# A change to a kernel

A Trainium2 kernel in raw Bass. Each change is traced through the code before it is run; then its result is given, and at the end why.

## The inputs

From the reference program:

~~~python
D_MODEL = 1024
BATCH = 1
SEQ = 256
DEPTH = 2
DEC_BATCH = 1
DEC_SEQ = 256
PAST_LEN = 128
N_EVEN = (DEPTH + 1) // 2
N_ODD = DEPTH // 2
ALPHA = (2.0 * DEPTH) ** 0.25
BETA = (8.0 * DEPTH) ** -0.25
LN_EPS = 1e-5
D_FF = 2816
CONV_W = 4
CONV_PAD_LEFT = 2
ML_WIDTH = D_MODEL
ML_HEADS = 4
ML_DH = ML_WIDTH // ML_HEADS
ML_QKV_BLOCK = 4
ML_NBLK = ML_WIDTH // ML_QKV_BLOCK
ML_CHUNK = 128
LRU_WIDTH = D_MODEL
LRU_BLOCKS = 16
LRU_BDIM = LRU_WIDTH // LRU_BLOCKS
LRU_C = 8.0
HG_HEADS = 8
HG_DH = 128
HG_WIDTH = HG_HEADS * HG_DH
HG_CHUNK = 16
RET_HEADS = 4
RET_DK = 256
RET_DV = 256
RET_QK_WIDTH = RET_HEADS * RET_DK
RET_WIDTH = RET_HEADS * RET_DV
RET_CHUNK = 128
ROPE_BASE = 10000.0
EVEN_SIZES = [ML_WIDTH, ML_WIDTH, LRU_WIDTH, LRU_WIDTH]
ODD_SIZES = [HG_WIDTH] * 5 + [RET_QK_WIDTH, RET_QK_WIDTH, RET_WIDTH, RET_WIDTH]
EVEN_IN = sum(EVEN_SIZES)
ODD_IN = sum(ODD_SIZES)
kernel_name = 'hybrid_bidir_mlstm_rglru_hgrn2_retnet_encoder'
~~~

The reference program's inputs, by name, type and shape:

~~~text
x_prompt: float32 [1, 256, 1024]
x_sample: float32 [1, 256, 1024]
ffn_a_w_in: float32 [2, 1024, 5632]
ffn_a_w_out: float32 [2, 2816, 1024]
ffn_b_w_in: float32 [2, 1024, 5632]
ffn_b_w_out: float32 [2, 2816, 1024]
ln_g: float32 [2, 3, 1024]
ln_b: float32 [2, 3, 1024]
ev_w_in: float32 [1, 1024, 4096]
ev_w_out: float32 [1, 2048, 1024]
ml_conv_w: float32 [1, 4, 1024]
ml_conv_b: float32 [1, 1024]
ml_wq: float32 [1, 256, 4, 4]
ml_wk: float32 [1, 256, 4, 4]
ml_wv: float32 [1, 256, 4, 4]
ml_w_ig: float32 [1, 2, 3072, 4]
ml_b_ig: float32 [1, 2, 4]
ml_w_fg: float32 [1, 2, 3072, 4]
ml_b_fg: float32 [1, 2, 4]
ml_norm_g: float32 [1, 1024]
lru_conv_w: float32 [1, 4, 1024]
lru_conv_b: float32 [1, 1024]
lru_w_a: float32 [1, 2, 16, 64, 64]
lru_b_a: float32 [1, 2, 1024]
lru_w_x: float32 [1, 2, 16, 64, 64]
lru_b_x: float32 [1, 2, 1024]
lru_lambda: float32 [1, 2, 1024]
od_w_in: float32 [1, 1024, 9216]
od_w_out: float32 [1, 2048, 1024]
hg_lb_logits: float32 [2, 1024]
hg_norm_g: float32 [1, 1024]
ret_norm_g: float32 [1, 1024]
~~~

## The kernel

This version passes the check below. Parts that the changes do not touch are left out, as marked.

~~~python
from contextlib import ExitStack
import concourse.bass as bass
import numpy as np
from concourse import mybir
F32 = mybir.dt.float32
F32R = mybir.dt.float32r
U8 = mybir.dt.uint8
ALU = mybir.AluOpType
ACT = mybir.ActivationFunctionType
P = 128
SEQS, L = 2, 256
T = SEQS * L
SB = L // P
NB = SEQS * SB
D = 1024
KD = D // P
FF = 2816
FT = FF // P
KH = FT // 2
DEPTH = 2
ALPHA = (2.0 * DEPTH) ** 0.25
EPS = 1e-5
IN_SLOTS, OUT_SLOTS = 2 * FT, 2 * KD
EV_SLOTS, OD_SLOTS = 5 * KD, 10 * KD
NH = 4
HT = 2
HG = 8
LEVELS = 7
BY_ACT = (0, 1, 3, 4, 6, 7)
LOW_DVE = (4, 7)
PAD = 3
VEC = {}
for _name, _n in (("ln_g", 6 * KD), ("ln_b", 6 * KD), ("ml_cw", 4 * KD), ("ml_cb", KD), ("ml_g", KD),
                  ("lru_cw", 4 * KD), ("lru_cb", KD), ("b_a", 2 * KD), ("b_x", 2 * KD), ("lam", 2 * KD),
                  ("lb", 2 * KD), ("hg_g", KD), ("ret_g", KD)):
    VEC[_name] = sum(n for _, n in VEC.values()), _n
NV = sum(n for _, n in VEC.values())
CON = {}
for _name, _n in (("ident", P), ("mean_d", P), ("mean_256", P), ("mean_128", P), ("ones", P),
                  ("tri", 2 * L), ("bd", 32)):
    CON[_name] = sum(n for _, n in CON.values()), _n
NC = sum(n for _, n in CON.values())
NO = 2 * L + NH * 3 * P
def build(nc, a):
    off = [(nc.sbuf_base + 63) // 64 * 64]
    def at(name, shape, dt, where):
        return nc.alloc_sbuf_tensor_at(name, shape, dt, offset=where)
    def size(shape, dt):
        n = 1
        for s in shape[1:]:
            n *= s
        return (n * (1 if dt == U8 else 4) + 31) // 32 * 32
    def sb(name, shape, dt=F32, area=off):
        t = at("sb_" + name, shape, dt, area[0])
        area[0] += size(shape, dt)
        assert area[0] <= nc.sbuf_usable_end, (name, area[0], nc.sbuf_usable_end)
        return t
# ... lines 58 to 61 left out
    xh = sb("xh", [P, KD, T], F32R)
# ... lines 63 to 73 left out
    lb = sb("lb", [P, 3, KD])
    gT = sb("gT", [P, 2, NB, NH])
    odd_area = [off[0]]
    odc = sb("odc", [P, NO], F32, odd_area)
    ev_area = [off[0]]
    negM = sb("negM", [NH, 2, T], F32, ev_area)
    thr = sb("thr", [NH, 2, T], F32, ev_area)
    free = (max(odd_area[0], ev_area[0]) + 511) // 512 * 512
    fa = [free]
    hh = sb("hh", [P, FT, T], F32R, fa)
    hl = sb("hl", [P, FT, T], F32R, fa)
    sg = sb("sg", [P, 2, T], F32, fa)
    hf = sb("hf", [P, 2, T], F32, fa)
    lt = at("sb_lt", [P, 4, T], F32, fa[0] - 4 * T * 4)
    mask_f = at("sb_mask_f", [P, LEVELS, P], F32, fa[0] - LEVELS * P * 4)
    ma = [free]
    yhA = sb("yhA", [P, KD, T], F32R, ma)
    ylA = sb("ylA", [P, KD, T], F32R, ma)
    yB = ma[0]
    yhB = sb("yhB", [P, KD, T], F32R, ma)
    ylB = sb("ylB", [P, KD, T], F32R, ma)
    q_all = at("sb_q_all", [P, KD, T], F32, free)
    k_all = at("sb_k_all", [P, KD, T], F32, free + KD * T * 4)
    tmp = ma[0]
    va = [tmp]
    vT = sb("vT", [P, NB, D], F32, va)
    e0 = [ev_area[0] - 4 * T * 4]
    cc = sb("cc", [P, T], F32, e0)
    cv = sb("cv", [P, SEQS, L], F32, e0)
    vf = sb("vf", [P, T], F32, e0)
    bd = sb("bd", [P, 3, P], F32, e0)
# ... lines 105 to 130 left out
    TA = sb("TA", [P, 3, T], F32, ha)
    TB = sb("TB", [P, 3, T // 2], F32, ha)
    Lo = sb("Lo", [P, 2, T], F32, ha)
    Up = sb("Up", [P, 2, T], F32, ha)
    KQ = sb("KQ", [P, 2, 2, T], F32, ha)
# ... lines 136 to 154 left out
    def cn(name):
        o, n = CON[name]
        return con[:, o:o + n]
    def vc(name, i, n=1):
        return vec[:, bass.ds(VEC[name][0] + i, n)]
    ident, tri = cn("ident"), cn("tri")
    cos, sin = odc[:, 0:L], odc[:, L:2 * L]
    def seqs(ap):
        return ap.rearrange("p (s t) -> p s t", s=SEQS)
    def blocks(ap):
        return ap.rearrange("p (b t) -> p b t", b=NB)
    def halves(ap, B):
        v = ap.rearrange("p r (n two b) -> p r n two b", two=2, b=B)
        return v[:, :, :, 0, :], v[:, :, :, 1, :]
    def spread(ap, B):
        return ap[:, :, :, None].to_broadcast([P, 2, T // (2 * B), B])
    with ExitStack() as ctx:
        ps = ctx.enter_context(nc.psum_tensor("ps", [P, 8, T], F32))
        def sem(name):
            return ctx.enter_context(nc.semaphore("s_" + name))
        const_in, odd_in, out_done = sem("const_in"), sem("odd_in"), sem("out_done")
        x_in = [sem(f"x_in{k}") for k in range(KD)]
        raw_in, bd_in = [sem("raw_in0"), sem("raw_in1")], sem("bd_in")
        hi_done, lo_done, w_used = sem("hi_done"), sem("lo_done"), sem("w_used")
        prep_d, prep_a = sem("prep_d"), sem("prep_a")
        step_done = sem("step_done")
        y_done, mean_mm, sum_done, sq_done = sem("y_done"), sem("mean_mm"), sem("sum_done"), sem("sq_done")
        var_mm, var_in, rstd_done = sem("var_mm"), sem("var_in"), sem("rstd_done")
        msq_done, sub_done = sem("msq_done"), sem("sub_done")
        x_dve, x_act, xh_done, xl_pool, xl_dve = (sem(n) for n in ("x_dve", "x_act", "xh_done", "xl_pool", "xl_dve"))
        scaled = sem("scaled")
        silu_done, glu_done, h_done = sem("silu_done"), sem("glu_done"), sem("h_done")
        um_zero, u_ev, c_lin, c_done, bd_done = sem("um_zero"), sem("u_ev"), sem("c_lin"), sem("c_done"), sem("bd_done")
        q_mm, k_mm, v_mm, q_ev, k_ev, v_ev = (sem(n) for n in ("q_mm", "k_mm", "v_mm", "q_ev", "k_ev", "v_ev"))
        vt_mm, vt_ev, gates_mm, gtok_ev, rows_mm = (sem(n) for n in ("vt_mm", "vt_ev", "gates_mm", "gtok_ev", "rows_mm"))
        rows_a, g_done, marg_done, thr_done, gT_mm, gT_ev = (
            sem(n) for n in ("rows_a", "g_done", "marg_done", "thr_done", "gT_mm", "gT_ev"))
        mb_mm, part_in, qk_mm, t_done, e_done, s_done = (
            sem(n) for n in ("mb_mm", "part_in", "qk_mm", "t_done", "e_done", "s_done"))
        den_mm, abs_done, dmax_done, att_done, z_done = (
            sem(n) for n in ("den_mm", "abs_done", "dmax_done", "att_done", "z_done"))
        pv_mm, hv_done, hmean_mm, hcen_done, hsq_done = (
            sem(n) for n in ("pv_mm", "hv_done", "hmean_mm", "hcen_done", "hsq_done"))
        hvar_mm, hvar_in, hrstd_done = sem("hvar_mm"), sem("hvar_in"), sem("hrstd_done")
# ... lines 199 to 215 left out
        stages = []
# ... lines 217 to 219 left out
        MIX_EVEN, MIX_ODD = NH + KD, HG + NH
        EV_U, EV_M, EV_G = (lambda t: 3 * t), (lambda t: 3 * t + 1), (lambda t: 3 * t + 2)
        EV_Z = {(0, 0): 24, (0, 1): 25, (1, 0): 30, (1, 1): 31, (2, 0): 34, (2, 1): 35, (3, 0): 36, (3, 1): 37}
        ROW_BANKS = (3, 4, 5, 7)
        LRU_BANKS, QKV_BANKS = (5, 3, 4, 7), (1, 0, 5)
        EV_F = (26, 27, 28, 29, 32, 33, 38, 39)
        OD_R = 5 + 7 * HG - 1
        def od_slot(h, j):
            return 5 + 7 * h + j
        def od_next(h, k):
            return od_slot(h, (0, 2, 4, 5, 6)[k])
        def od_ret(r, m):
            return OD_R + 6 * r + m
        class Slot:
            def __init__(self, n0, i, per, j):
                self.half, self.par = n0 // 2 + (per // 2) * i + j // 2, j % 2
                self.n = 2 * self.half + self.par
        block = ctx.enter_context(nc.Block())
        @block.sync
        def _(sync):
            def load(src, kt, sl):
                sync.wait_ge(hi_done, sl.n + 1)
                sync.wait_ge(lo_done, sl.n + 1)
                sync.dma_start(raw[:, sl.par, 0:kt * P], src).then_inc(raw_in[sl.par], 16)
            def stream(w, first, n, kt, n0, begun=False):
                if begun:
                    load(slot_of(w, first + 1), kt, Slot(n0, 0, 2, 1))
                with sync.Fori(int(begun), n // 2) as i:
                    for j in range(2):
                        load(slot_of(w, first + 2 * i + j), kt, Slot(n0, i, 2, j))
            def slot_of(w, n):
                return w[bass.ds(n, 1), :, :].rearrange("a p c -> (a p) c")
            load(slot_of(a["w_in"], 0), KD, Slot(0, 0, 2, 0))
            for k in range(KD):
                sync.dma_start(x[:, k, :], a["x_in"][k, :, :]).then_inc(x_in[k], 16)
            for kind, n0, fi in stages:
                if kind == "ffn":
                    stream(a["w_in"], fi * IN_SLOTS, IN_SLOTS, KD, n0, begun=n0 == 0)
                    stream(a["w_out"], fi * OUT_SLOTS, OUT_SLOTS, KH, n0 + IN_SLOTS)
                elif kind == "even":
                    for t in range(KD):
                        for j in (EV_U(t), EV_M(t), EV_G(t)):
                            load(slot_of(a["w_ev"], j), KD, Slot(n0, 0, 2, j))
                        if t == 0:
                            sync.wait_ge(lzero, 1)
                        else:
                            sync.wait_ge(lg_mm, 4 * t)
                        for b in range(2):
                            sync.dma_start(lbd[64 * b:64 * b + 64, :, 64 * b:64 * b + 64],
                                           a["w_lru"][2 * t + b, :, :, :].rearrange(
                                               "c g d -> c g d")).then_inc(bd_in, 16)
                    stream(a["w_ev"], 3 * KD, 2 * KD, KD, n0 + 3 * KD)
                    stream(a["w_evo"], 0, KD, KD, n0 + EV_SLOTS)
                else:
                    sync.wait_ge(mix_done, MIX_EVEN)
                    sync.dma_start(odc[:], a["odc"]).then_inc(odd_in, 16)
                    stream(a["w_od"], 0, OD_SLOTS, KD, n0)
                    stream(a["w_odo"], 0, KD, KD, n0 + OD_SLOTS)
            for k in range(KD):
                by_act = sum(m <= k for m in BY_ACT)
                if k in BY_ACT:
                    sync.wait_ge(x_act, len(BY_ACT) * (len(stages) - 1) + by_act)
                else:
                    sync.wait_ge(x_dve, (KD - len(BY_ACT)) * (len(stages) - 1) + k + 1 - by_act)
                sync.dma_start(a["out"][k, :, :], x[:, k, :]).then_inc(out_done, 16)
            sync.wait_ge(out_done, 16 * KD)
        @block.gpsimd
        def _(pool):
            pool.sem_inc(lo_done, 2)
            for t, name in ((con, "con"), (vec, "vec"), (mask_f, "pmask"), (w4, "w4"), (wg, "wg"), (gb, "gb"), (sel, "sel")):
                pool.dma_start(t[:], a[name]).then_inc(const_in, 16)
            def lo(kt, sl):
                pool.wait_ge(hi_done, sl.n + 3)
                n = kt * P
                pool.tensor_tensor(wl[:, sl.par, 0:n], raw[:, sl.par, 0:n], wh[:, sl.par, 0:n].bitcast(F32),
                                   ALU.subtract).then_inc(lo_done, 1)
            def los(n, kt, n0, last, begun=False):
                if begun:
                    lo(kt, Slot(n0, 0, 2, 2))
                with pool.Fori(int(begun), n // 2 - 1) as i:
                    for j in range(1, 3):
                        lo(kt, Slot(n0, i, 2, j))
                lo(kt, Slot(n0, n // 2 - 1, 2, 1))
                if last:
                    lo(last, Slot(n0, n // 2 - 1, 2, 2))
            def low_of_x(n):
                for k in range(KD):
                    if k not in LOW_DVE:
                        pool.wait_ge(xh_done, KD * n + k + 1)
                        pool.tensor_tensor(xl[:, k, :], x[:, k, :], xh[:, k, :].bitcast(F32),
                                           ALU.subtract).then_inc(xl_pool, 1)
            lo(KD, Slot(0, 0, 2, 0))
            low_of_x(0)
            lo(KD, Slot(0, 0, 2, 1))
            for st, (kind, n0, fi) in enumerate(stages):
                more = st < len(stages) - 1
                if kind == "ffn":
                    los(IN_SLOTS, KD, n0, KH, begun=True)
                    los(OUT_SLOTS, KH, n0 + IN_SLOTS, KD if more else 0)
                elif kind == "even":
                    los(EV_SLOTS, KD, n0, KD, begun=True)
                    los(KD, KD, n0 + EV_SLOTS, KD if more else 0)
                else:
                    los(OD_SLOTS, KD, n0, KD, begun=True)
                    los(KD, KD, n0 + OD_SLOTS, KD if more else 0)
                if more:
                    lo(KD, Slot(stages[st + 1][1], 0, 2, 1))
                    low_of_x(st + 1)
        @block.tensor
        def _(pe):
            pe.sem_inc(w_used, 2)
            def proj(bank, kt, sl, rh, rl, start=True, stop=True, ks=None):
                first, end = ks or (0, kt)
                if first == 0:
                    pe.wait_ge(hi_done, sl.n + 3)
                    pe.wait_ge(lo_done, sl.n + 3)
                out = ps[:, bank, :]
                for k in range(first, end):
                    w_h, w_l = (w[:, sl.par, k * P:k * P + P] for w in (wh, wl))
                    pe.matmul(out, w_h, rh(k), start=start and k == 0, stop=False)
                    pe.matmul(out, w_l, rh(k), start=False, stop=False)
                    mm = pe.matmul(out, w_h, rl(k), start=False, stop=stop and k == kt - 1)
                if end == kt:
                    mm.then_inc(w_used, 1)
            def of_x(bank, sl, fresh=None, ks=None):
                def x_h(k):
                    if fresh is not None:
                        pe.wait_ge(xh_done, KD * fresh + k + 1)
                    return xh[:, k, :]
                def x_l(k):
                    if fresh is not None:
                        s, n = (xl_dve, LOW_DVE) if k in LOW_DVE else (xl_pool, tuple(set(range(KD)) - set(LOW_DVE)))
                        pe.wait_ge(s, len(n) * fresh + sum(m <= k for m in n))
                    return xl[:, k, :]
                proj(bank, KD, sl, x_h, x_l, ks=ks)
            def ffn_in(fi, n0, st):
                with pe.Fori(0, FT // 2) as i:
                    for b in range(2):
                        pe.wait_ge(glu_done, FT * fi + 2 * i + b + 1)
                        of_x(2 * b, Slot(n0, i, 4, 2 * b), st if b == 0 else None)
                        of_x(2 * b + 1, Slot(n0, i, 4, 2 * b + 1))
            def out_phase(ln, n0, kt, parts, second_half=None):
# ... lines 362 to 385 left out
                pe.matmul(ps[:, 6, :], cn("mean_d"), lt[:, 0, :], start=True, stop=False)
                pe.wait_ge(sq_done, (KD - 1) * ln + KD - 2)
                pe.matmul(ps[:, 7, :], cn("mean_d"), lt[:, 1, :], start=True, stop=False)
                pe.wait_ge(y_done, KD * (ln + 1) + 2)
                pe.matmul(ps[:, 6, :], cn("mean_d"), x[:, KD - 1, :], start=False, stop=True).then_inc(mean_mm, 1)
                pe.wait_ge(sq_done, (KD - 1) * (ln + 1))
                pe.matmul(ps[:, 7, :], cn("mean_d"), lt[:, 2, :], start=False, stop=True).then_inc(var_mm, 1)
            def head_mean(c, bank, src, banked):
                pe.wait_ge(hv_done, c + 1)
                banked()
                for z in range(HT):
                    mm = pe.matmul(ps[:, bank, :], cn("mean_256"), src[:, z, :], start=z == 0, stop=z == HT - 1)
                mm.then_inc(hmean_mm, 1)
            def head_var(c, bank, src):
                pe.wait_ge(hsq_done, c + 1)
                for z in range(HT):
                    mm = pe.matmul(ps[:, bank, :], cn("mean_256"), src(z), start=z == 0, stop=z == HT - 1)
                mm.then_inc(hvar_mm, 1)
            def even(n0, st):
                def sl(j):
                    return Slot(n0, 0, 2, j)
# ... lines 407 to 468 left out
                def keys_queries(h):
                    for q in range(SEQS):
                        for sb_ in range(SB):
                            for z in range(HT):
                                o = q * L + sb_ * P
                                mm = pe.matmul(ps[:, 6 + q, sb_ * L:(sb_ + 1) * L], k_all[:, HT * h + z, o:o + P],
                                               q_all[:, HT * h + z, q * L:(q + 1) * L],
                                               start=z == 0, stop=z == HT - 1)
                    mm.then_inc(qk_mm, 1)
                def early_out(f, bank):
                    def y_b(k):
                        if f == 0 and k in (0, KD - 1):
                            pe.wait_ge(mix_done, KD - (k == 0))
                        return yhB[:, k, :]
                    proj(bank, KD, sl(EV_F[f]), y_b, lambda k: ylB[:, k, :])
# ... lines 484 to 558 left out
                def sl(j):
                    return Slot(n0, 0, 2, j)
                for m in range(5):
                    of_x(m, sl(m), st if m == 0 else None)
                def turn_i(h):
                    pe.wait_ge(a_i, h + 1)
                    for b_ in range(NB):
                        mm = pe.transpose(ps[:, 3, b_ * P:(b_ + 1) * P], hi_[:, b_ * P:(b_ + 1) * P], ident)
                    mm.then_inc(a_vt_mm, 1)
                def variance(h):
                    pe.wait_ge(a_sq, h + 1)
                    pe.matmul(ps[:, 3 if h < HG - 1 else 6, :], cn("mean_128"), hsq[:], start=True,
                              stop=True).then_inc(a_var, 1)
                def mix(h):
                    last = h == HG - 1
                    def nxt(k, *ks):
                        of_x(k, sl(od_next(h, k)), ks=ks or None)
                    def value(*ks):
                        of_x(4, sl(od_slot(h, 1)), ks=ks)
                    def gate(*ks):
                        of_x(3, sl(od_slot(h, 3)), ks=ks)
                    def turn_v():
                        pe.wait_ge(rv_ev, h + 1)
                        for b_ in range(NB):
                            mm = pe.transpose(ps[:, 4, b_ * P:(b_ + 1) * P], rv[:, b_ * P:(b_ + 1) * P], ident)
                        mm.then_inc(rvt_mm, 1)
# ... lines 585 to 666 left out
                def early_out(r, z):
                    proj(z, KD, sl(od_ret(r, 4 + z) if r < NH - 1 else od_ret(r, z)),
                         lambda k: yhA[:, k, :], lambda k: ylA[:, k, :])
                def scores(r, bank):
                    for q in range(SEQS):
                        for sb_ in range(SB):
                            for z in range(HT):
                                o = q * L + sb_ * P
                                mm = pe.matmul(ps[:, bank + q, sb_ * L:(sb_ + 1) * L], rk[:, r % 2, z, o:o + P],
                                               rq[:, r % 2, z, q * L:(q + 1) * L], start=z == 0, stop=z == HT - 1)
                    mm.then_inc(rqk_mm, 1)
                def values(r, bank):
                    pe.wait_ge(ratt_done, r + 1)
                    for z in range(HT):
                        for q in range(SEQS):
                            for sb_ in range(SB):
                                mm = pe.matmul(ps[:, bank + z, q * L:(q + 1) * L], vst[:, HT * r + z, q * SB + sb_, :],
                                               ratt[:, q, sb_, :], start=sb_ == 0, stop=sb_ == SB - 1)
                    mm.then_inc(pv_mm, 1)
                def squares(r):
                    head_var(NH + r, 7, lambda z: rq[:, r % 2, z, :])
# ... lines 688 to 745 left out
                    def y(fresh):
                        def tile(k):
                            if fresh and k in (0, KD - HT):
                                pe.wait_ge(mix_done, mixed - (k == 0))
                            return y_h[:, k, :]
                        return tile
# ... lines 752 to 757 left out
        def _(act):
            def split(kt, sl):
                act.wait_ge(raw_in[sl.par], 16 * (sl.half + 1))
                act.wait_ge(w_used, sl.n + 1)
                act.activation(wh[:, sl.par, 0:kt * P], raw[:, sl.par, 0:kt * P], ACT.Copy).then_inc(hi_done, 1)
            def ln_and_exp():
                act.preload_act_table_set("natural_log_exp_and_others")
            def used(sl):
                act.wait_ge(w_used, sl.n + 3)
            def ffn(fi, n0, nxt):
                def tile(i, b, after, begun=False):
                    if not begun:
                        split(KD, Slot(n0, i, 4, 2 * b + 1))
                    split(after, Slot(n0, i, 4, 2 * b + 2))
                    used(Slot(n0, i, 4, 2 * b))
                    act.wait_ge(glu_done, FT * fi + 2 * i + b + 1)
                    act.activation(sg[:, b, :], ps[:, 2 * b, :], ACT.Silu).then_inc(silu_done, 1)
# ... lines 775 to 780 left out
                tile(FT // 2 - 1, 1, KH)
                out_splits(n0 + IN_SLOTS, KH, nxt)
            def out_splits(n0, kt, nxt, n=OUT_SLOTS):
                with act.Fori(0, n // 2 - 1) as i:
                    split(kt, Slot(n0, i, 2, 1))
                    split(kt, Slot(n0, i, 2, 2))
                split(kt, Slot(n0, n // 2 - 1, 2, 1))
                if nxt:
                    split(KD, Slot(n0, n // 2 - 1, 2, 2))
            def layer_norm(ln):
                ln_and_exp()
                if ln < len(stages) - 1:
                    split(KD, Slot(stages[ln + 1][1], 0, 2, 1))
                act.wait_ge(mean_mm, 2 * ln + 2)
                act.activation(lt[:, 0, :], ps[:, 6, :], ACT.Square).then_inc(msq_done, 1)
                act.wait_ge(var_in, ln + 1)
                act.activation(lt[:, 1, :], lt[:, 3, :], ACT.Ln).then_inc(rstd_done, 1)
                act.wait_ge(rstd_done, 2 * ln + 1)
                act.activation(ps[:, 7, :], lt[:, 1, :], ACT.Exp, scale=-0.5).then_inc(rstd_done, 1)
                for k in range(KD):
                    if k in BY_ACT:
                        act.wait_ge(scaled, KD * ln + k + 1)
                        act.activation(x[:, k, :], x[:, k, :], ACT.Identity,
                                       bias=vc("ln_b", ln * KD + k)).then_inc(x_act, 1)
                    if ln < len(stages) - 1:
                        if k in BY_ACT:
                            act.wait_ge(x_act, len(BY_ACT) * ln + sum(m <= k for m in BY_ACT))
                        else:
                            act.wait_ge(x_dve, (KD - len(BY_ACT)) * ln + sum(m not in BY_ACT for m in range(k + 1)))
                        act.activation(xh[:, k, :], x[:, k, :], ACT.Copy).then_inc(xh_done, 1)
            def head_square(c, src, dst):
                act.wait_ge(hcen_done, c + 1)
                act.activation(dst, src[:], ACT.Square).then_inc(hsq_done, 1)
            def head_rstd(c, r):
                ln_and_exp()
                act.wait_ge(hvar_in, c + 1)
                act.activation(r, r, ACT.Ln).then_inc(hrstd_done, 1)
                act.wait_ge(hrstd_done, 2 * c + 1)
                act.activation(r, r, ACT.Exp, scale=-0.5).then_inc(hrstd_done, 1)
            def even(n0):
                def sl(j):
                    return Slot(n0, 0, 2, j)
                def v_turned(m):
                    act.wait_ge(vt_mm, m + 1)
                    act.activation(vT[:, :, m * P:(m + 1) * P], blocks(ps[:, 7, :]), ACT.Copy).then_inc(vt_ev, 1)
                def decay_root(t):
                    act.wait_ge(lw_done, 2 * t + 2)
                    act.activation(th[:, 0, :, :], th[:, 0, :, :], ACT.Sqrt, scale=0.25).then_inc(lsq_done, 1)
                def gelu(t):
                    used(sl(EV_G(t)))
                    act.activation(lgl[:], ps[:, 2, :], ACT.Gelu_apprx_tanh).then_inc(gelu_done, 1)
                def decay(t):
                    act.wait_ge(lt_done, 4 * t + 2)
                    for d in range(2):
                        act.activation(la[:, d, :], th[:, 0, d, :], ACT.Exp,
                                       scale=sp[:, 1, d * KD + t:d * KD + t + 1],
                                       bias=sp[:, 1, d * KD + t:d * KD + t + 1]).then_inc(la_done, 1)
                    act.wait_ge(la_done, 2 * t + 2)
                    for d in range(2):
                        act.activation(th[:, 0, d, :], th[:, 0, d, :], ACT.Tanh,
                                       scale=sp[:, 2, d * KD + t:d * KD + t + 1],
                                       bias=sp[:, 2, d * KD + t:d * KD + t + 1]).then_inc(lw_done, 1)
                for t in range(KD):
                    used(sl(EV_U(t)))
                    if t == 0:
                        act.wait_ge(lzero, 1)
                    else:
                        act.wait_ge(lx_done, t)
                    act.activation(lum[:, :, 2:2 + L], seqs(ps[:, 1, :]), ACT.Copy).then_inc(lu_ev, 1)
                    if t >= 1:
                        decay_root(t - 1)
# ... lines 852 to 858 left out
                    else:
                        act.wait_ge(v_mm, t)
                        act.wait_ge(c_lin, t)
                    act.activation(um[:, :, 2:2 + L], seqs(ps[:, 0, :]), ACT.Copy).then_inc(u_ev, 1)
                    split(KD, sl(EV_U(t + 1)))
                    act.wait_ge(c_lin, t + 1)
                    if t >= 1:
                        act.wait_ge(k_mm, t)
                    act.activation(seqs(cc[:]), cv[:], ACT.Silu, bias=vc("ml_cb", t)).then_inc(c_done, 1)
                    if t >= 1:
                        act.wait_ge(mix_done, t)
                    for g in range(2):
                        for d in range(2):
                            act.wait_ge(lg_mm, 4 * t + 2 * g + d + 1)
                            act.activation(th[:, g, d, :], ps[:, LRU_BANKS[2 * g + d], :], ACT.Tanh, scale=0.5,
                                           bias=hbias[:, (2 * g + d) * KD + t:(2 * g + d) * KD + t + 1]).then_inc(lt_done, 1)
                    act.wait_ge(q_mm, t + 1)
                    act.activation(q_all[:, t, :], ps[:, QKV_BANKS[0], :], ACT.Copy).then_inc(q_ev, 1)
                    act.wait_ge(k_mm, t + 1)
                    act.activation(k_all[:, t, :], ps[:, QKV_BANKS[1], :], ACT.Copy, scale=1.0 / 16.0).then_inc(k_ev, 1)
                    act.wait_ge(v_mm, t + 1)
                    if t >= 1:
                        act.wait_ge(vt_mm, t)
                    act.activation(vf[:], ps[:, QKV_BANKS[2], :], ACT.Copy).then_inc(v_ev, 1)
                    split(KD, sl(EV_M(t + 1)))
                    decay(t)
                act.wait_ge(gates_mm, 1)
                act.activation(gtok[:].rearrange("p b y h -> p (b y h)"), ps[:, 6, 0:NB * 4 * NH],
                               ACT.Copy).then_inc(gtok_ev, 1)
                v_turned(KD - 1)
                decay_root(KD - 1)
                ln_and_exp()
                act.wait_ge(lix_done, KD)
                for d in range(2):
                    act.wait_ge(rows_mm, 2 * d + 2)
                    act.activation(gi[:, d, :], ps[0:NH, ROW_BANKS[2 * d], :], ACT.Identity,
                                   bias=gb[:, 2 * d:2 * d + 1]).then_inc(rows_a, 1)
                    act.activation(gf[:, d, :], ps[0:NH, ROW_BANKS[2 * d + 1], :], ACT.Identity,
                                   bias=gb[:, 2 * d + 1:2 * d + 2]).then_inc(rows_a, 1)
                act.wait_ge(rows_a, 4)
                act.activation(g1[:], gf[:], ACT.Abs).then_inc(rows_a, 1)
                act.wait_ge(rows_a, 5)
                act.activation(g1[:], g1[:], ACT.Exp, scale=-1.0).then_inc(rows_a, 1)
                act.wait_ge(rows_a, 6)
                act.activation(g2[:], g1[:], ACT.Ln, bias=1.0).then_inc(rows_a, 1)
                split(KD, sl(EV_F[0]))
                gelu(KD - 1)
                act.wait_ge(gT_mm, 1)
                act.activation(gT[:].rearrange("p d b h -> p (d b h)"), ps[:, 4, 0:2 * NB * NH],
                               ACT.Copy).then_inc(gT_ev, 1)
                split(KD, sl(EV_F[1]))
                act.wait_ge(marg_done, 1)
                act.activation(thr[:], g1[:], ACT.Exp).then_inc(thr_done, 1)
                def gate(h, z):
                    used(sl(EV_Z[h, z]))
                    act.activation(zs[:, z, :], ps[:, z, :], ACT.Sigmoid).then_inc(z_done, 1)
# ... lines 915 to 918 left out
                for h in range(NH):
# ... lines 920 to 939 left out
                    act.wait_ge(pv_mm, h + 1)
                    act.activation(hv[:], ps[:, 2:4, :], ACT.Copy).then_inc(hv_done, 1)
                    if h in (1, 2):
                        gate(h, 1)
# ... lines 944 to 947 left out
            def odd(n0):
                def sl(j):
                    return Slot(n0, 0, 2, j)
                def ahead(j):
                    split(KD, sl(j + 2))
                for m in range(2, 7):
                    split(KD, sl(m))
                def value(h):
                    used(sl(3 if h == 0 else od_next(h - 1, 3)))
                    if h >= 1:
                        act.wait_ge(rvt_mm, h)
                    act.activation(hi_[:], ps[:, 3, :], ACT.Copy).then_inc(a_i, 1)
                def front(h):
                    used(sl(0 if h == 0 else od_next(h - 1, 0)))
                    if h >= 1:
                        act.wait_ge(a_diag_mm, h)
                    act.activation(hq[:], ps[:, 0, :], ACT.Sigmoid).then_inc(a_sig, 1)
                    for d in range(2):
                        used(sl(1 + d if h == 0 else od_next(h - 1, 1 + d)))
                        act.activation(TA[:, d, :], ps[:, 1 + d, :], ACT.Sigmoid).then_inc(a_sig, 1)
                    used(sl(4 if h == 0 else od_next(h - 1, 4)))
                    if h >= 1:
                        act.wait_ge(mix_done, MIX_EVEN + h - 1)
                    act.activation(hgs[:, h % 2, :], ps[:, 4, :], ACT.Sigmoid).then_inc(a_sig, 1)
                def root(h):
                    act.wait_ge(a_vin, h + 1)
                    act.activation(hrs[:], hrs[:], ACT.Ln).then_inc(a_rstd, 1)
                    act.wait_ge(a_rstd, 2 * h + 1)
                    act.activation(hrs[:], hrs[:], ACT.Exp, scale=-0.5).then_inc(a_rstd, 1)
                def mix(h):
                    act.wait_ge(a_vt_mm, h + 1)
                    if h >= 1:
                        act.wait_ge(a_pv, h)
                    act.activation(hvt[:], blocks(ps[:, 3, :]), ACT.Copy).then_inc(a_vt, 1)
                    for l in range(LEVELS):
                        if l == 0:
# ... lines 984 to 993 left out
                        elif l == 2:
                            ahead(od_slot(h, 1))
                            act.activation(rv[:], ps[:, 4, :], ACT.Copy).then_inc(rv_ev, 1)
                            if h >= 1:
                                root(h - 1)
                        elif l == 3:
                            ahead(od_slot(h, 2))
                        elif l == 4:
                            ahead(od_slot(h, 3))
                            act.activation(gst[:, h, :], ps[:, 3, :], ACT.Copy).then_inc(rg_ev, 1)
                            act.wait_ge(rvt_mm, h + 1)
                            act.activation(vst[:, h, :, :], blocks(ps[:, 4, :]), ACT.Copy).then_inc(rvt_ev, 1)
                        elif l == 5:
                            if h < HG - 1:
# ... lines 1008 to 1016 left out
                    act.wait_ge(a_off_mm, h + 1)
                    act.activation(hat[:, 1, :, :], blocks(ps[:, 5, :]), ACT.Copy).then_inc(a_off, 1)
                    if h < HG - 1:
                        front(h + 1)
# ... lines 1021 to 1031 left out
                def ret(r):
# ... lines 1033 to 1038 left out
                    act.wait_ge(pv_mm, c + 1)
                    act.activation(rhv[:], ps[:, 6:8, :] if r == 0 else ps[:, 4:6, :], ACT.Copy).then_inc(hv_done, 1)
                    if more:
                        ahead(od_ret(r, 2 if r == 0 else 1))
# ... lines 1043 to 1055 left out
            for k in range(KD):
                act.wait_ge(x_in[k], 16)
                act.activation(xh[:, k, :], x[:, k, :], ACT.Copy).then_inc(xh_done, 1)
            split(KD, Slot(0, 0, 2, 1))
            act.wait_ge(const_in, 16 * 7)
# ... lines 1061 to 1064 left out
            act.wait_ge(prep_a, 2)
            act.activation(sp[:, 1, :], sp[:, 1, :], ACT.Ln, bias=1.0).then_inc(prep_a, 1)
            act.wait_ge(prep_d, 1)
            act.activation(lb[:, 0:2, :], lb[:, 0:2, :], ACT.Exp).then_inc(prep_a, 1)
# ... lines 1069 to 1080 left out
        def _(dve):
            steps = [0]
            def step(ins, n=None):
                steps[0] += 1
                ins.then_inc(step_done, 1)
                dve.wait_ge(step_done, steps[0] + loop[0])
            loop = [0]
            class passes:
                def __init__(self, var, n, per):
                    self.var, self.n, self.per = var, n, per
                def __enter__(self):
                    loop[0], self.at = self.per * self.var, steps[0]
                def __exit__(self, *_):
                    assert steps[0] - self.at == self.per, (steps[0] - self.at, self.per)
                    steps[0] += self.per * (self.n - 1)
                    loop[0] = 0
            def ffn(fi, n0):
                n_ = FT // 2
                with dve.Fori(0, n_) as i, passes(i, n_, 2):
                    for b in range(2):
# ... lines 1101 to 1108 left out
                        dve.tensor_tensor(hl[:, bass.ds(j, 1), :].rearrange("p a t -> p (a t)"), hf[:, b, :],
                                          hh_j.bitcast(F32), ALU.subtract).then_inc(h_done, 1)
            def residual(ln, n0, per):
                S, Q, sq = (lt[:, k, :] for k in range(3))
                c = ps[:, 6, :]
                def done(i, k):
                    return Slot(n0, i, 2 * per, per * (k + 1) - 1).n + 3
# ... lines 1116 to 1127 left out
                step(dve.tensor_tensor(Q, x[:, 1, :], x[:, 1, :], ALU.mult))
                dve.tensor_tensor(Q, Q, sq, ALU.add).then_inc(sq_done, 1)
                def from_c(x_k):
                    if per == 2:
                        return dve.scalar_tensor_tensor(x_k, x_k, ALPHA, c, ALU.mult, ALU.subtract)
                    return dve.tensor_tensor(x_k, x_k, c, ALU.subtract)
                def add(x_k, b, used):
                    dve.wait_ge(w_used, used)
                    dve.tensor_tensor(x_k, x_k, ps[:, 4 + b, :], ALU.add).then_inc(y_done, 1)
                def sums(x_k, k):
                    dve.wait_ge(y_done, KD * ln + k + 3)
                    dve.wait_ge(sum_done, (KD - 2) * ln + k - 1)
                    dve.tensor_tensor(S, S, x_k, ALU.add).then_inc(sum_done, 1)
                    dve.wait_ge(sq_done, (KD - 1) * ln + k - 1)
                    step(dve.tensor_tensor(sq, x_k, x_k, ALU.mult))
                    dve.tensor_tensor(Q, Q, sq, ALU.add).then_inc(sq_done, 1)
                n_ = KD // 2 - 2
                with dve.Fori(0, n_) as i, passes(i, n_, 4):
# ... lines 1146 to 1152 left out
                from_c(x[:, last - 1, :])
                step(from_c(x[:, last, :]))
                add(x[:, last - 1, :], 0, done(n_, 2))
                sums(x[:, last - 1, :], last - 1)
                add(x[:, last, :], 1, done(n_, 3))
                dve.wait_ge(y_done, KD * (ln + 1) + 2)
                dve.wait_ge(sq_done, (KD - 1) * ln + KD - 2)
                dve.tensor_tensor(sq, x[:, last, :], x[:, last, :], ALU.mult).then_inc(sq_done, 1)
            def layer_norm(ln):
                def sub(k):
                    dve.tensor_tensor(x[:, k, :], x[:, k, :], ps[:, 6, :], ALU.subtract).then_inc(sub_done, 1)
                def shift(k):
                    dve.wait_ge(scaled, KD * ln + k + 1)
                    dve.tensor_scalar(x[:, k, :], x[:, k, :], vc("ln_b", ln * KD + k), None,
                                      ALU.add).then_inc(x_dve, 1)
                dve.wait_ge(msq_done, ln + 1)
                sub(0)
                dve.wait_ge(var_mm, ln + 1)
                dve.scalar_tensor_tensor(lt[:, 3, :], ps[:, 7, :], EPS, lt[:, 0, :], ALU.add,
                                         ALU.subtract).then_inc(var_in, 1)
                for k in range(1, 4):
                    sub(k)
                dve.wait_ge(rstd_done, 2 * ln + 2)
                for k in range(KD):
                    dve.wait_ge(sub_done, KD * ln + k + 1)
                    dve.scalar_tensor_tensor(x[:, k, :], x[:, k, :], vc("ln_g", ln * KD + k), ps[:, 7, :],
                                             ALU.mult, ALU.mult).then_inc(scaled, 1)
                    if k + 4 < KD:
                        sub(k + 4)
                    if k not in BY_ACT:
                        shift(k)
                    if k - 2 in LOW_DVE and ln < len(stages) - 1:
                        low_of_x(ln + 1, k - 2)
                if ln < len(stages) - 1:
                    for k in range(KD - 2, KD):
                        if k in LOW_DVE:
                            low_of_x(ln + 1, k)
                dve.wait_ge(scaled, KD * (ln + 1))
            def low_of_x(n, k):
                dve.wait_ge(xh_done, KD * n + k + 1)
                dve.tensor_tensor(xl[:, k, :], x[:, k, :], xh[:, k, :].bitcast(F32), ALU.subtract).then_inc(xl_dve, 1)
            def head_cen(c, bank, v):
                dve.wait_ge(hmean_mm, c + 1)
                dve.tensor_tensor(v[:], v[:], ps[:, bank, None, :].to_broadcast([P, HT, T]),
                                  ALU.subtract).then_inc(hcen_done, 1)
            def head_norm(c, bank, v, r, g, tile, z_, yh, yl):
                dve.wait_ge(hvar_mm, c + 1)
                dve.tensor_scalar(r, ps[:, bank, :], EPS, None, ALU.add).then_inc(hvar_in, 1)
                dve.wait_ge(hrstd_done, 2 * c + 2)
                step(dve.tensor_tensor(v[:], v[:], r[:, None, :].to_broadcast([P, HT, T]), ALU.mult))
                for z in range(HT):
                    ins = dve.scalar_tensor_tensor(v[:, z, :], v[:, z, :], vc(g, tile + z), z_[:, z, :], ALU.mult,
                                                   ALU.mult)
                step(ins)
                y_h = yh[:, bass.ds(tile, HT), :]
                step(dve.tensor_copy(y_h, v[:]))
                dve.tensor_tensor(yl[:, bass.ds(tile, HT), :], v[:], y_h.bitcast(F32),
                                  ALU.subtract).then_inc(mix_done, 1)
            def conv(src, dst, w, b, t):
                for j in range(4):
                    wj = vc(w, KD * j + t)
                    if j:
                        ins = dve.scalar_tensor_tensor(dst[:], src[:, :, j:j + L], wj, dst[:], ALU.mult, ALU.add)
                    elif b:
                        ins = dve.tensor_scalar(dst[:], src[:, :, 0:L], wj, vc(b, t), ALU.mult, ALU.add)
                    else:
                        ins = dve.tensor_scalar(dst[:], src[:, :, 0:L], wj, None, ALU.mult)
                    if j < 3:
                        step(ins)
                return ins
            def even(n0):
# ... lines 1224 to 1227 left out
                def scaled_input(t):
                    dve.wait_ge(lsq_done, t + 1)
                    step(dve.scalar_tensor_tensor(root, la[:], 1.0, root, ALU.add, ALU.mult))
                    step(dve.tensor_tensor(root, root, ix, ALU.mult))
                def scans(t):
                    for q in range(SEQS):
                        c = slice(q * L, (q + 1) * L)
                        dve.tensor_tensor_scan(ix[:, 0, c], la[:, 0, c], root[:, 0, c], 0.0, ALU.mult, ALU.add)
                        ins = dve.tensor_tensor_scan(ix[:, 1, c][:, ::-1], la[:, 1, c][:, ::-1],
                                                     root[:, 1, c][:, ::-1], 0.0, ALU.mult, ALU.add)
                    step(ins)
                def recurrent_out(t):
                    step(dve.tensor_tensor(ix[:, 0, :], ix[:, 0, :], ix[:, 1, :], ALU.add))
                    dve.wait_ge(gelu_done, t + 1)
                    step(dve.tensor_tensor(ix[:, 0, :], ix[:, 0, :], lgl[:], ALU.mult))
                    step(dve.tensor_copy(yhB[:, t, :], ix[:, 0, :]))
                    dve.tensor_tensor(ylB[:, t, :], ix[:, 0, :], yhB[:, t, :].bitcast(F32),
                                      ALU.subtract).then_inc(mix_done, 1)
                for t in range(KD):
                    if t >= 1:
# ... lines 1248 to 1274 left out
                def scan(dst, d0, d1, op0, op1):
                    for q in range(SEQS):
                        for d in range(2):
                            def way(t_):
                                return t_ if d == 0 else t_[:, ::-1]
                            c = slice(q * L, (q + 1) * L)
                            ins = dve.tensor_tensor_scan(way(dst[:, d, c]), d0(d, c, way), way(d1(d, c)), 0.0, op0, op1)
                    return ins
                ones = cn("ones")[0:NH, 0:1].to_broadcast([NH, L])
                step(scan(g2, lambda d, c, way: ones, lambda d, c: gf[:, d, c], ALU.mult, ALU.add))
                dve.tensor_tensor(gi[:], gi[:], g2[:], ALU.subtract).then_inc(g_done, 1)
                dve.wait_ge(g_done, 1)
                step(scan(g1, lambda d, c, way: way(gi[:, d, c]), lambda d, c: gi[:, d, c], ALU.max, ALU.max))
# ... lines 1288 to 1291 left out
                def early_out(f, bank):
                    dve.wait_ge(w_used, Slot(n0, 0, 2, EV_F[f]).n + 3)
                    dve.scalar_tensor_tensor(x[:, f, :], x[:, f, :], ALPHA, ps[:, bank, :], ALU.mult,
                                             ALU.add).then_inc(part_in, 1)
# ... lines 1296 to 1363 left out
                def variance(h):
                    dve.wait_ge(a_var, h + 1)
                    dve.tensor_scalar(hrs[:], ps[:, 3 if h < HG - 1 else 6, :], EPS, None, ALU.add).then_inc(a_vin, 1)
                def out_of(h):
                    dve.wait_ge(a_rstd, 2 * h + 2)
                    step(dve.scalar_tensor_tensor(ho[:], ps[:, 7, :], vc("hg_g", h), hrs[:], ALU.mult, ALU.mult))
                    step(dve.tensor_tensor(ho[:], ho[:], hgs[:, h % 2, :], ALU.mult))
                    step(dve.tensor_copy(yhA[:, h, :], ho[:]))
                    dve.tensor_tensor(ylA[:, h, :], ho[:], yhA[:, h, :].bitcast(F32),
                                      ALU.subtract).then_inc(mix_done, 1)
                def mix(h):
                    def pred(l):
                        dve.wait_ge(a_lv_mm, LEVELS * h + l + 1)
                        dve.copy_predicated(hat[:, 0, :, :], pmask[:, l, None, :].to_broadcast([P, NB, P]),
                                            blocks(ps[:, 6 - l % 2, :])).then_inc(a_pred, 1)
                        dve.wait_ge(a_pred, LEVELS * h + l + 1)
# ... lines 1380 to 1409 left out
                def rope(r, bank, dst, done, j):
                    dve.wait_ge(w_used, Slot(n0, 0, 2, j).n + 3)
                    t1, t2 = seqs(ps[:, bank, :]), seqs(ps[:, bank + 1, :])
                    co, si = (v[:, None, :].to_broadcast([P, SEQS, L]) for v in (cos, sin))
                    for k, (t_, v) in enumerate(((t1, co), (t2, si), (t1, si), (t2, co))):
                        ins = dve.tensor_tensor(seqs(rt[:, k, :]), t_, v, ALU.mult)
                    step(ins)
                    dve.tensor_tensor(dst[:, r % 2, 0, :], rt[:, 0, :], rt[:, 1, :], ALU.subtract)
                    dve.tensor_tensor(dst[:, r % 2, 1, :], rt[:, 2, :], rt[:, 3, :], ALU.add).then_inc(done, 1)
                    dve.wait_ge(done, r + 1)
                def early_out(r, z):
                    dve.wait_ge(w_used, Slot(n0, 0, 2, od_ret(r, 4 + z) if r < NH - 1 else od_ret(r, z)).n + 3)
                    k = 2 * r + z
                    dve.scalar_tensor_tensor(x[:, k, :], x[:, k, :], ALPHA, ps[:, z, :], ALU.mult,
                                             ALU.add).then_inc(part_in, 1)
# ... lines 1425 to 1487 left out
    def put(name, v):
        o, n = CON[name]
        con[:, o:o + n] = v
# ... lines 1491 to 1511 left out
        def both(diff):
            fwd = np.where(diff >= 0, np.exp(np.minimum(diff * lg[h], 0.0)), 0.0)
            bwd = np.where(diff <= 0, np.exp(np.minimum(-diff * lg[NH - 1 - h], 0.0)), 0.0)
            return (fwd + bwd) / np.sqrt(HT * P)
# ... lines 1516 to 1519 left out
    def cols(w):
        return np.asarray(w).reshape(-1, P).T
    def slots(w, kh, tiles):
        k, m = w.shape
        w = w.reshape(kh, k // P // kh, P, m // P, P).transpose(3, 0, 2, 1, 4)[tiles]
        return w.reshape(len(tiles) * kh, P, -1)
# ... lines 1526 to 1535 left out
    def inner(h):
        return [part * KD + h for part in range(5)]
    def turn(part, r):
        return [(5 + part) * KD + HT * r + z for z in range(HT)]
# ... lines 1540 to 1545 left out
    f, at = odo[0::2], 5 + 7 * HG - 1
# ... lines 1547 to 1565 left out
def kernel(**inputs):
    import concourse.bacc as bacc
    from concourse.bass_utils import run_bass_kernel_spmd
    arrays = _layout(inputs)
    nc = bacc.Bacc("TRN2", target_bir_lowering=False, num_devices=1)
    aps = {k: nc.dram_tensor(k, w.shape, mybir.dt.from_np(w.dtype), kind="ExternalInput").ap()
           for k, w in arrays.items()}
    aps["out"] = nc.dram_tensor("out", (KD, P, T), F32, kind="ExternalOutput").ap()
    build(nc, aps)
    r = run_bass_kernel_spmd(nc, [arrays], core_ids=[0])
    y = r.results[0]["out"].reshape(D, SEQS, L).transpose(1, 2, 0)
    return np.ascontiguousarray(y[0:1]), np.ascontiguousarray(y[1:2])
~~~

## The check

Each version is built for the chip and then run in the instruction-level simulator with its race detector on. The run must end, and the outputs must be finite and agree with the reference within bounds. A version can fail by a data race, a semaphore race, a deadlock, NaN or inf, wrong values, a read of memory that it has not written, or a refusal by the build. The simulator fills memory that was never written with NaN and refuses most reads of bytes that still belong to an earlier tile. The race detector takes semaphore waits and drains, with what follows from them, as order. Queue order serves between TensorE's matmuls and transposes, except in the row-tile case below; on another engine it does not order a compute instruction's write after an earlier compute instruction's read, whatever the distance. It also counts as data races, when nothing orders them, two engines on one PSUM bank and 32-partition quadrant, reads included; two matmuls from different row tiles of one tiling mode into one bank and quadrant; and two Pool instructions in which different Q7 cores both read or both write the same 16 partitions, the cores being counted from each operand's start partition. A wait on an engine's compute instruction covers its earlier compute instructions. Most reads of SBUF or PSUM bytes last written under another tensor's name are refused, padding included.

## Change 1, to the kernel above

~~~diff
--- before.py
+++ after.py
@@ -27,6 +27,7 @@
 HG = 8
 LEVELS = 7
 BY_ACT = (0, 1, 3, 4, 6, 7)
+SUB_POOL = (4, 5, 6, 7)
 LOW_DVE = (4, 7)
 PAD = 3
 VEC = {}
@@ -86,6 +87,7 @@
     hf = sb("hf", [P, 2, T], F32, fa)
     lt = at("sb_lt", [P, 4, T], F32, fa[0] - 4 * T * 4)
     mask_f = at("sb_mask_f", [P, LEVELS, P], F32, fa[0] - LEVELS * P * 4)
+    mean_c = at("sb_mean_c", [P, T], F32, free)
     ma = [free]
     yhA = sb("yhA", [P, KD, T], F32R, ma)
     ylA = sb("ylA", [P, KD, T], F32R, ma)
@@ -180,7 +182,7 @@
         step_done = sem("step_done")
         y_done, mean_mm, sum_done, sq_done = sem("y_done"), sem("mean_mm"), sem("sum_done"), sem("sq_done")
         var_mm, var_in, rstd_done = sem("var_mm"), sem("var_in"), sem("rstd_done")
-        msq_done, sub_done = sem("msq_done"), sem("sub_done")
+        msq_done, mean_ev, sub_done, sub_pool = sem("msq_done"), sem("mean_ev"), sem("sub_done"), sem("sub_pool")
         x_dve, x_act, xh_done, xl_pool, xl_dve = (sem(n) for n in ("x_dve", "x_act", "xh_done", "xl_pool", "xl_dve"))
         scaled = sem("scaled")
         silu_done, glu_done, h_done = sem("silu_done"), sem("glu_done"), sem("h_done")
@@ -306,8 +308,14 @@
                 for k in range(KD):
                     if k not in LOW_DVE:
                         pool.wait_ge(xh_done, KD * n + k + 1)
+                        if n and k in BY_ACT:
+                            pool.wait_ge(x_act, len(BY_ACT) * (n - 1) + sum(m <= k for m in BY_ACT))
                         pool.tensor_tensor(xl[:, k, :], x[:, k, :], xh[:, k, :].bitcast(F32),
                                            ALU.subtract).then_inc(xl_pool, 1)
+            def centre(ln):
+                pool.wait_ge(mean_ev, ln + 1)
+                for k in SUB_POOL:
+                    pool.tensor_tensor(x[:, k, :], x[:, k, :], mean_c[:], ALU.subtract).then_inc(sub_pool, 1)
             lo(KD, Slot(0, 0, 2, 0))
             low_of_x(0)
             lo(KD, Slot(0, 0, 2, 1))
@@ -322,6 +330,7 @@
                 else:
                     los(OD_SLOTS, KD, n0, KD, begun=True)
                     los(KD, KD, n0 + OD_SLOTS, KD if more else 0)
+                centre(st)
                 if more:
                     lo(KD, Slot(stages[st + 1][1], 0, 2, 1))
                     low_of_x(st + 1)
@@ -793,6 +802,7 @@
                     split(KD, Slot(stages[ln + 1][1], 0, 2, 1))
                 act.wait_ge(mean_mm, 2 * ln + 2)
                 act.activation(lt[:, 0, :], ps[:, 6, :], ACT.Square).then_inc(msq_done, 1)
+                act.activation(mean_c[:], ps[:, 6, :], ACT.Copy).then_inc(mean_ev, 1)
                 act.wait_ge(var_in, ln + 1)
                 act.activation(lt[:, 1, :], lt[:, 3, :], ACT.Ln).then_inc(rstd_done, 1)
                 act.wait_ge(rstd_done, 2 * ln + 1)
@@ -800,13 +810,14 @@
                 for k in range(KD):
                     if k in BY_ACT:
                         act.wait_ge(scaled, KD * ln + k + 1)
+                        if ln < len(stages) - 1:
+                            act.activation(xh[:, k, :], x[:, k, :], ACT.Identity,
+                                           bias=vc("ln_b", ln * KD + k)).then_inc(xh_done, 1)
+                            act.wait_ge(xh_done, KD * (ln + 1) + k + 1)
                         act.activation(x[:, k, :], x[:, k, :], ACT.Identity,
                                        bias=vc("ln_b", ln * KD + k)).then_inc(x_act, 1)
-                    if ln < len(stages) - 1:
-                        if k in BY_ACT:
-                            act.wait_ge(x_act, len(BY_ACT) * ln + sum(m <= k for m in BY_ACT))
-                        else:
-                            act.wait_ge(x_dve, (KD - len(BY_ACT)) * ln + sum(m not in BY_ACT for m in range(k + 1)))
+                    elif ln < len(stages) - 1:
+                        act.wait_ge(x_dve, (KD - len(BY_ACT)) * ln + sum(m not in BY_ACT for m in range(k + 1)))
                         act.activation(xh[:, k, :], x[:, k, :], ACT.Copy).then_inc(xh_done, 1)
             def head_square(c, src, dst):
                 act.wait_ge(hcen_done, c + 1)
@@ -1165,20 +1176,22 @@
                     dve.wait_ge(scaled, KD * ln + k + 1)
                     dve.tensor_scalar(x[:, k, :], x[:, k, :], vc("ln_b", ln * KD + k), None,
                                       ALU.add).then_inc(x_dve, 1)
+                own_ = KD - len(SUB_POOL)
                 dve.wait_ge(msq_done, ln + 1)
-                sub(0)
                 dve.wait_ge(var_mm, ln + 1)
                 dve.scalar_tensor_tensor(lt[:, 3, :], ps[:, 7, :], EPS, lt[:, 0, :], ALU.add,
                                          ALU.subtract).then_inc(var_in, 1)
-                for k in range(1, 4):
+                dve.wait_ge(mean_ev, ln + 1)
+                for k in range(own_):
                     sub(k)
                 dve.wait_ge(rstd_done, 2 * ln + 2)
                 for k in range(KD):
-                    dve.wait_ge(sub_done, KD * ln + k + 1)
+                    if k < own_:
+                        dve.wait_ge(sub_done, own_ * ln + k + 1)
+                    else:
+                        dve.wait_ge(sub_pool, len(SUB_POOL) * ln + k + 1 - own_)
                     dve.scalar_tensor_tensor(x[:, k, :], x[:, k, :], vc("ln_g", ln * KD + k), ps[:, 7, :],
                                              ALU.mult, ALU.mult).then_inc(scaled, 1)
-                    if k + 4 < KD:
-                        sub(k + 4)
                     if k not in BY_ACT:
                         shift(k)
                     if k - 2 in LOW_DVE and ln < len(stages) - 1:
@@ -1190,6 +1203,8 @@
                 dve.wait_ge(scaled, KD * (ln + 1))
             def low_of_x(n, k):
                 dve.wait_ge(xh_done, KD * n + k + 1)
+                if n and k in BY_ACT:
+                    dve.wait_ge(x_act, len(BY_ACT) * (n - 1) + sum(m <= k for m in BY_ACT))
                 dve.tensor_tensor(xl[:, k, :], x[:, k, :], xh[:, k, :].bitcast(F32), ALU.subtract).then_inc(xl_dve, 1)
             def head_cen(c, bank, v):
                 dve.wait_ge(hmean_mm, c + 1)
~~~

### Trace

**Step 1, the hunks.**
- `SUB_POOL = (4, 5, 6, 7)`: new constant.
- `mean_c`: [128, 512] F32, 2048 bytes a partition at `free`, over the first tile of `hh`, `yhA` and `q_all`.
- Semaphores `mean_ev` and `sub_pool` are added.
- Pool `low_of_x`: adds a wait on `x_act` for `BY_ACT` tiles when n > 0.
- Pool `centre(ln)`: waits for `mean_ev`, subtracts `mean_c` from x tiles 4 to 7 in place; called after each stage's `los`.
- ACT `layer_norm`: a Copy of bank 6 into `mean_c`; `xh` of `BY_ACT` tiles now comes from Identity on unshifted x, and x is shifted afterwards.
- DVE `layer_norm`: centres tiles 0 to 3 only, after `mean_ev`; tiles 4 to 7 are awaited through `sub_pool`.
- DVE `low_of_x`: adds an `x_act` wait.

**Step 2, is `mean_c` legal and free?** It adds no space, being an alias. Pool reads and writes SBUF only (`x`, `mean_c`); the PSUM read is on ACT, which may read PSUM. The prior content of these bytes in an ffn is `hh[:, 0, :]`, read by TensorE in the output projection. ACT writes `mean_c` after `act.wait_ge(mean_mm, 2 * ln + 2)`, and that increment comes from a matmul issued after the stage's projections. The check says a wait on an engine's compute instruction covers its earlier compute instructions, so the old reads are ordered. In even and odd, `yhA` tile 0 is also read by DVE for `ylA`, whose `mix_done` TensorE awaits before using the tile. Some of `out_phase` is left out, but its printed tail settles the position of this increment.

**Step 3, does a later reader see stale `mean_c` bytes under another name?** The next user writes first: ACT `q_all[:, 0, :]` in even, DVE `yhA[:, 0, :]` in odd. In even, `q_all` waits for `q_mm`, which lies behind projections that wait for `xl_pool`; those Pool instructions follow `centre`. In odd, DVE itself has waited for `sub_pool`. The writers of `hh` are partly left out, yet their inputs descend from the same projections. No conflict appears in the printed lines.

**Step 4, counts.** `mean_ev` gains 1 a layer norm, awaited at ln + 1. `sub_done` gains 4: for ln = 0 the waits are 1 to 4, for ln = 1 they are 5 to 8. `sub_pool` gains 4: k = 4 waits for 4·ln + 1, k = 7 for 4·ln + 4. Only one engine increments each. The counts agree.

**Step 5, can it deadlock?** Pool reaches `centre` after `lo(last, ...)`, whose `hi_done` comes from the ACT splits in `out_splits`, before ACT's `layer_norm`. ACT then needs `mean_mm`, which needs weights already split and lowered. The split of slot 1 in `layer_norm` precedes the new Copy, and its `lo` comes after `centre`; nothing in the current layer norm needs that `lo`. DVE's `low_of_x` for tile 4 runs at k = 6 and waits for `x_act` of tile 4, whose `scaled` came at k = 4. Tile 7 is handled after the loop. No cycle.

**Step 6, the swapped ACT order.** For k = 0, ln = 0: the Identity into `xh` increments `xh_done` to 8·1 + 1 = 9, and ACT waits for 9 before rewriting x. Thus the read of x is complete. Readers of x for `xl` wait for `x_act` at 6·(n − 1) + rank; tile 0 gives 1, tile 4 gives 4, tile 7 gives 6. Tiles 2 and 5 keep `x_dve` before the Copy, so `xh_done` carries that order. `xh` takes the same value as before, so values hold.

**Step 7, PSUM banks.** Bank 6: ACT's Square and Copy read it; DVE reads it only after `dve.wait_ge(mean_ev, ln + 1)`. Bank 7: DVE's variance read follows `var_mm`, and ACT's Exp write follows `var_in`. While ACT reads bank 6, TensorE may write bank 7, which is a different bank. Clean.

**Step 8, is Pool's write of x tiles 4 to 7 ordered after every earlier access?** Every write of those tiles in `residual` ends with `add(x[:, last, :], 1, ...)`, which takes `y_done` to KD·(ln + 1) + 2. TensorE waits for that, reads `x[:, KD - 1, :]` and increments `mean_mm`; ACT follows, then `mean_ev`, then Pool. The adds and TensorE's reads are therefore ordered.

DVE's reads are the other part. Tile 6 is squared in `sums`; counting `sq_done` for ln = 0, the first Q add gives 1, and k = 2 to 6 give 2 to 6. TensorE waits for `(KD - 1) * ln + KD - 2` = 6 before the `mean_mm` matmul, so squares up to tile 6 are covered.

Tile 7 is read by `dve.tensor_tensor(sq, x[:, last, :], x[:, last, :], ALU.mult).then_inc(sq_done, 1)`, the seventh increment. TensorE awaits it with `pe.wait_ge(sq_done, (KD - 1) * (ln + 1))`, but that wait stands after the matmul with `.then_inc(mean_mm, 1)`.

**Step 9, can another chain bring `sq_done` = 7 to Pool?** ACT before the Copy waits for `mean_mm` = 2 only; the Square before it has the same wait. ACT's `var_in` wait, which descends from `var_mm`, is behind the Copy. Pool's `centre` has `pool.wait_ge(mean_ev, ln + 1)` alone, and no `sub_pool` instruction waits for `var_mm`. Pool's earlier `lo` work depends on weight splits, not on this square. Before the change, `sub(7)` was on DVE, behind `dve.wait_ge(var_mm, ln + 1)`, which implied the seventh increment. Moving tile 7 to Pool lost that order.

So Pool's write of `x[:, 7, :]` and DVE's read of `x[:, 7, :]` have no path between them in either direction: DVE's square precedes DVE's later waits on Pool, but that orders only what comes after them. Three Pool subtractions ahead of tile 7 give time, so the value is likely right; time is not order for the detector.

**Step 10, other new neighbours.** Successive Pool subtractions touch different tiles, all from partition 0, so each Q7 core stays with its own partitions. `low_of_x` on Pool reads x behind `xh_done` and `x_act`, both behind `scaled`, itself behind `sub_pool`. The output DMA follows `x_act` or `x_dve`. Nothing more is found.

**Step 11, weighing.** Space, counts, values and progress hold. The one fault is the unordered pair on x tile 7, present at the first layer norm on any schedule when order is taken from semaphores. The forecast is a data race between DVE's last square and Pool's in-place subtraction.

Verdict before the run: it fails with a data race (chance of passing: 6 in 100).

### Result

The version failed with a data race.

~~~text
RaceCondition: Single-core race (core 0)
WRITE(sb_x_51) without proper synchronization with prior op READ(sb_x_51) which is DVE instruction #117, but this WRITE is only synchronized with DVE instructions through #116.
Prior Instruction I-10147 : DVE TensorTensor wait:S[s_sq_done]>=6 out=[dt.float32@sb_lt_73_set+1024:[[2048, 128], [1, 512]]] in=[dt.float32@sb_x_51_set+3584:[[4096, 128], [1, 512]], dt.float32@sb_x_51_set+3584:[[4096, 128], [1, 512]]] op=AluOpType.mult  update:S[s_sq_done]++1
Current Instruction I-747 :  PL TensorTensor out=[dt.float32@sb_x_51_set+3584:[[4096, 128], [1, 512]]] in=[dt.float32@sb_x_51_set+3584:[[4096, 128], [1, 512]], dt.float32@sb_mean_c_75_set:[[512, 128], [1, 512]]] op=AluOpType.subtract  update:S[s_sub_pool]++1
~~~

## Trying a fix

Steps 8 and 9 found this: DVE #117, I-10147, is the square of tile 7 (offset 3584); Pool's I-747 is ordered only through #116. `centre` needs `sq_done` at (KD - 1)·(ln + 1), awaited just before tile 7, leaving tiles 4 to 6 free to start.

~~~diff
--- before.py
+++ after.py
@@ -316,4 +316,6 @@
                 pool.wait_ge(mean_ev, ln + 1)
                 for k in SUB_POOL:
+                    if k == KD - 1:
+                        pool.wait_ge(sq_done, (KD - 1) * (ln + 1))
                     pool.tensor_tensor(x[:, k, :], x[:, k, :], mean_c[:], ALU.subtract).then_inc(sub_pool, 1)
             lo(KD, Slot(0, 0, 2, 0))
~~~

The square of tile 7 is the seventh `sq_done` increment of each layer norm, so waits for 7, 14 and onward order Pool's write after it. DVE issues that square without needing Pool's centring, so no cycle arises, and later increments come from DVE behind the counted ones. The remaining risk is a second fault around the `mean_c` alias or the swapped ACT order, partly resting on left-out lines; the printed chains look sound. Chance of passing: 88 in 100.

The patched version passed the check.

The pass confirms the forecast: the wait orders Pool's write of x tile 7 after the square. It cures the fault and keeps the whole change; the only overlap given up is the unsafe one, since tiles 4 to 6 still need `mean_ev` alone. The same wait ahead of the loop would also serve, with more order than needed. The `mean_c` alias and the swapped ACT order passed with it, not alone, and the patched version was not run on a chip.

## Why change 1 failed

The rule comes from the message and from the Trainium skill's architecture page: engines run in parallel and synchronize only through semaphores. Before the change, `sub(7)` stood on DVE behind `dve.wait_ge(var_mm, ln + 1)`, which follows the last square. A chip is exposed too: if DVE's square lags, it reads centred data and the variance is wrong. Three earlier Pool subtractions make that unlikely; not run.

The trace in hindsight. The forecast was right, by the right cause. Steps 8 and 9 decided it, and their count of `sq_done` holds: 1 + 5 increments through tile 6, and one more for tile 7. Step 10's remark on Q7 cores holds, since all operands start at partition 0. Steps 2 and 3 leaned on partly left-out `out_phase` and `ffn`; the patched version, which keeps `mean_c` in place and passes, settles the aliasing and the swapped ACT order for the checker.

To carry over. When an in-place update moves to another engine, recheck each earlier reader and writer of every tile it writes, the last one above all, against the exact semaphore value that the new engine's wait implies.
